# A change to a kernel

A Trainium2 kernel in raw Bass. Each change is traced through the code before it is run; then its result is given, and at the end why.

## The inputs

From the reference program:

~~~python
D_MODEL = 2048
BATCH = 1
SEQ = 256
DEPTH = 1
GDN_HEADS = 8
GDN_HEAD_DIM = 128
GDN_WIDTH = GDN_HEADS * GDN_HEAD_DIM
CONV_WIDTH = 4
GDN_CHUNK = 64
MOBA_HEADS = 8
MOBA_HEAD_DIM = 128
MOBA_WIDTH = MOBA_HEADS * MOBA_HEAD_DIM
MOBA_BLOCK = 256
MOBA_TOPK = 3
MOBA_QCHUNK = 128
NORM_EPS = 1e-6
NEG_INF = -1e30
SPLITS = (3 * GDN_WIDTH, GDN_WIDTH, GDN_HEADS, GDN_HEADS, 3 * MOBA_WIDTH, MOBA_WIDTH, D_MODEL, D_MODEL)
IN_WIDTH = 3 * GDN_WIDTH + GDN_WIDTH + 2 * GDN_HEADS + 3 * MOBA_WIDTH + MOBA_WIDTH + 2 * D_MODEL
D_MIX = D_MODEL
ROPE_THETA = 10000.0
RMS_EPS = 1e-6
NEG_INF_2 = -1e30
TINY = 1e-30
Q_BLOCK = 128
WIDTH_A = D_MIX // 2
HEAD_DIM_A = 128
N_HEADS_A = WIDTH_A // HEAD_DIM_A
N_KV_A = 2
GROUP_A = N_HEADS_A // N_KV_A
KV_A = N_KV_A * HEAD_DIM_A
CMP_BLOCK = 32
CMP_STRIDE = 16
CMP_HIDDEN = 256
SEL_BLOCK = 64
SEL_TOPK = 16
SEL_Q_CHUNK = 32
WIN_A = 512
FORCE_SCORE = 1e4
WIDTH_B = D_MIX - WIDTH_A
HEAD_DIM_B = 64
N_HEADS_B = WIDTH_B // HEAD_DIM_B
def setup_inputs(seed=0):
    out = dict(first_inputs(seed))
    for name, value in second_inputs(seed + 1).items():
        if name != "x":
            out[name + "_2"] = value
    return out
def setup_inputs(seed=0):
    import zlib
    import numpy as np
    out = dict(_drawn_inputs(seed))
    spreads = {}
    factors = {'cmp_k_w1_2': 3.62,
     'cmp_k_w2_2': 3.755,
     'cmp_k_pos_2': 8.0,
     'cmp_v_pos_2': 7.268,
     'sinks_2': 33.8,
     'norm_g_2': 8.0,
     'final_g_2': 32.793}
    for name, (base, spread) in spreads.items():
        noise = np.random.default_rng([zlib.crc32(name.encode()), seed]).standard_normal(out[name].shape)
        drawn = base * np.exp(spread * noise) if base else spread * noise
        out[name] = __import__('jax').numpy.asarray(drawn.astype(out[name].dtype))
    for name, factor in factors.items():
        out[name] = (out[name] * factor).astype(out[name].dtype)
    return out
~~~

## The kernel

This version passes the check below. Parts that the changes do not touch are left out, as marked.

~~~python
from contextlib import ExitStack
import numpy as np
import concourse.bass as bass
from concourse import mybir
F32 = mybir.dt.float32
F32R = mybir.dt.float32r
ALU = mybir.AluOpType
ACT = mybir.ActivationFunctionType
AXX = mybir.AxisListType.X
P = 128
SEQ = 256
NT = SEQ // P
D = 2048
KT = D // P
HEADS = 8
QUAD = 4
COLS = 512
PIECE_KT = 2
GDN_W = 1024
CONV = 4
# ... lines 21 to 44 left out
    def event(self, *key):
        self.n += self.step
        assert key not in self.seen, (self.name, key)
        self.seen[key] = self.n
        return self.sem, self.step
    def after(self, *key):
        if self.known is None:
            return self.sem, 1
        return self.sem, self.known[key]
# ... lines 54 to 59 left out
def groups():
# ... lines 61 to 68 left out
    for h in range(2):
        for n, part in enumerate("qk"):
# ... lines 71 to 79 left out
    for h in range(2):
        for n, part in enumerate("qk"):
# ... lines 82 to 118 left out
PIECES = []
END = {}
for _g, _group in enumerate(GROUPS):
    _own = [(_g, _k, _n, _i == 0, _i == len(_group.runs) - 1) for _i, (_k, _n) in enumerate(_group.runs)]
    if _group.kind == "cmp":
        _first = next(_m for _m, _piece in enumerate(PIECES) if GROUPS[_piece[0]].name == ("qb", 0))
        _turn = CMP_RUN + CMP_EVERY
        _first += CMP_EVERY + (0 if _group.name[1] == "k" else len(_own) // CMP_RUN * _turn)
        for _i, _piece in enumerate(_own):
# ... lines 128 to 130 left out
for _no, _piece in enumerate(PIECES):
    if _piece[4]:
        END[GROUPS[_piece[0]].name] = _no
TICKS = len(PIECES)
FULL = [_no for _no, _piece in enumerate(PIECES) if GROUPS[_piece[0]].kind != "cmp"]
FULL += range(TICKS, TICKS + 40)
LAST = 40
# ... lines 138 to 148 left out
    if tick == 0 or tick >= TICKS or tick not in FULL or tick == FINAL - 2 or -3 <= tick - BORDER <= 4:
        return None
    no = FULL[FULL.index(tick) + AHEAD]
    return no if no < TICKS else None
def conv_end(part, h):
    return END[("conv", part, h) if (part, h) == ("v", 1) else ("conv", part, h, 1)]
def plan():
    steps = [[] for _ in range(TICKS + LAST)]
    def at(tick, *step):
        steps[tick].append(step)
    for n in range(3, KT // 2):
        at(n - 2, "x_flip", n)
    for n in range(4):
        at((4, 5, 6, 6)[n], "sq1", n)
    at(6, "small_rows")
    at(7, "norm1")
    at(8, "r1_diag")
    at(10, "r1_row")
# ... lines 167 to 179 stand in the diff
        for part in "qk":
            for n in range(2):
                c = END[("conv", part, h, n)]
                at(c + 1, "raw_out", part, h, n)
                at(c + 2, "conv", part, h, n)
            at(c + 4, "conv_silu", part, h)
            at(c + 5, "conv_back", part, h)
            at(c + 7, "token_out", part, h)
        c = conv_end("v", h)
        if h == 0:
            at(END[("conv", "v", 0, 0)] + 1, "v_raw", 0, 0)
        at(c + 1, "v_raw", h, 1)
        at(c + 1, "v_shift", h)
        for n, later in enumerate(V_TICKS[h]):
            at(c + later, "v_tap", h, n)
        at(c + later + 1, "v_silu", h)
        at(c + later + 2 + h, "v_out", h)
    at(c + later + 1, "inv_zero")
    base = conv_end("v", 1) + 8
# ... lines 199 to 207 left out
    for h in range(2):
        for t in range(NT):
            s = base + 4 * h + 2 * t
            for n, step in enumerate(("lift", "pair_y", "pair_t", "join_y", "join_t")):
# ... lines 212 to 222 left out
    at(conv_end("v", 1) + 5, "z_norm", 0)
    at(conv_end("v", 1) + 25, "z_norm", 1)
# ... lines 225 to 248 left out
    for tick, ahead in ((-3, (-1, 1)), (-2, (0, 2)), (-1, (3,)), (0, (4,))):
        for n in ahead:
            if n == 4:
                at(c, "y_last", 1)
                at(c, "h2_hi", 1, 0)
                at(c, "h2_lo", 1, 0)
                at(c, "residual", 0, 1)
            at(c + tick, "split", c + n)
            if n == 3:
                at(c - 1, "h2_hi", 0, 0)
    at(c - 2, "y_last", 0)
# ... lines 260 to 266 left out
    at(c + 2, "h2_hi", 0, 1)
# ... lines 268 to 271 left out
    at(c + 2, "h2_hi", 1, 1)
# ... lines 273 to 276 left out
    at(c + 3, "split", c + 5)
    at(c + 3, "sq2", 0)
    at(c + 4, "h2_rows", 2)
    for t in range(NT):
        at(c + 4, "residual", 3, t)
    at(c + 4, "split", c + 6)
    at(c + 5, "sq2", 1)
    for t in range(NT):
        at(c + 5, "h2_flip", 3, t)
    at(c + 6, "h2_rows", 3)
    at(c + 6, "sq2", 2)
    at(c + 6, "sq2", 3)
# ... lines 289 to 318 left out
    for n, part in enumerate("kv"):
# ... lines 320 to 325 left out
    for m, name in enumerate((("zb", 0), ("zb", 1), ("za", 0), ("za", 1))):
# ... lines 327 to 335 left out
    at(FINAL - 3, "split", FINAL)
    at(FINAL - 2, "tail", 0)
    at(FINAL, "tail", 1)
    for tick in steps:
        tick.sort(key=lambda step: (step[0], step[-1]) not in (("att", 1), ("att", 2), ("catt", 2)))
    return steps
# ... lines 342 to 366 left out
def build(nc, known, ins, out):
    ctx = ExitStack()
    with ctx:
# ... lines 370 to 376 left out
        ctx.enter_context(nc.sbuf_tensor("arena", [P, (end - start) // 4 - 16], F32))
# ... lines 378 to 403 left out
        r1_row = place("r1_row", [P, SEQ], F32)
# ... lines 405 to 416 left out
        beta, g, gcum, ngcum, eg = (bit(NT * HEADS) for _ in range(5))
        k_v, k_low, k_beg = (bit(NT * HEADS) for _ in range(3))
# ... lines 419 to 424 left out
        cmx, cden, crden = bit(NT * HEADS), bit(NT * HEADS), bit(NT * HEADS)
        def tiles(ap, n):
            return ap.rearrange("p (t n) -> p t n", n=n)
        cursor[0] += (start - cursor[0]) % PHASE
        R0 = cursor[0]
        def arena(name, shape, dtype, kb):
            size = int(np.prod(shape[1:])) * 4
            assert R0 + kb * 1024 + size <= end, (name, kb, size, end - R0)
            return place(name, shape, dtype, R0 + int(kb * 1024))
        q_t = arena("q_t", [P, HEADS, SEQ], F32, 0)
        k_t = arena("k_t", [P, HEADS, SEQ], F32, 8)
        oa_hi = arena("oa_hi", [P, HEADS, SEQ], F32R, 0)
        oa_lo = arena("oa_lo", [P, HEADS, SEQ], F32R, 8)
        k_tok = arena("k_tok", [P, NT, HEADS, P], F32, 16)
        v_tok = arena("v_tok", [P, NT, HEADS, P], F32, 24)
        inv_t = arena("inv_t", [P, HEADS, NT, P], F32, 32)
        attn_t = arena("attn_t", [P, HEADS, NT, P], F32, 40)
# ... lines 442 to 447 stand in the diff
        small_block = arena("small_block", [2 * NT * 4 * QUAD, BLOCK, BLOCK], F32, 100)
        small_term = arena("small_term", [2 * NT * 4 * QUAD, BLOCK * BLOCK // 4], F32, 104)
        delta_u, delta_s, delta_r = (arena(f"delta_{n}", [P, QUAD, P], F32, 100 + 2 * i) for i, n in enumerate("usr"))
        delta_sq = arena("delta_sq", [P, NT, QUAD, P], F32, 100)
        raw = arena("raw", [P, QUAD, SEQ], F32, 48)
        cv = arena("cv", [P, QUAD, SEQ], F32, 52)
        v_late = [arena("v_raw", [P, NT, COLS], F32, 80)]
        v_late += [arena(f"v_late{j}", [P, NT, COLS], F32, kb) for j, kb in ((1, 32), (2, 36), (3, 84))]
        v_rows = arena("v_rows", [P, 2, CONV, COLS], F32, 64)
        sq = arena("sq", [P, NT, QUAD, P], F32, 60)
        x_in = arena("x_in", [P, NT, D], F32, 48)
        norm_rows = arena("norm_rows", [KT, P], F32, 64)
        norm_col = arena("norm_col", [P, KT], F32, 72)
        mzs = arena("mzs", [P, NT, HEADS, P], F32, 56)
        m_t = {"q": arena("mq_t", [P, HEADS, SEQ], F32, 64), "k": arena("mk_t", [P, HEADS, SEQ], F32, 72)}
        ob_hi = arena("ob_hi", [P, HEADS, SEQ], F32R, 64)
        ob_lo = arena("ob_lo", [P, HEADS, SEQ], F32R, 72)
# ... lines 465 to 485 left out
        kt2 = {n: arena(f"{n}_t", [P, 2, SEQ], F32, 8 + 2 * i) for i, n in enumerate(("kc", "vc", "ks", "kw"))}
        v2 = {n: arena(f"{n}_tok", [P, NT, 2, P], F32, 48 + 2 * i) for i, n in enumerate(("vs", "vw"))}
        kb_t = arena("kb_t", [P, 2, SEQ], F32, 52)
        vb = arena("vb", [P, NT, 2, 64], F32, 56)
        hs = {p: arena(f"hs_{p}", [P, 2, 2 * CMP_PAD], F32, 57 + 0.5 * i) for i, p in enumerate("kv")}
# ... lines 491 to 497 left out
        blk = {p: arena(f"blk_{p}", [P, CMP_L, 32], F32, 16 + 4 * i) for i, p in enumerate("kv")}
# ... lines 499 to 508 left out
        aux = ctx.enter_context(nc.psum_tensor("aux", [P, AUX, COLS], F32))
        block_scratch = [nc.dram_tensor(f"{n}_scratch", [4, NT, HEADS, BLOCK, BLOCK], F32, kind="Internal").ap()
                         for n in ("block", "solved")]
        g_scratch, k_scratch = (nc.dram_tensor(f"{n}_row_scratch", [NT * HEADS, P], F32, kind="Internal").ap()
# ... lines 513 to 532 left out
        pe_did = signal("pe_did")
        act_did = signal("act_did")
        dve_did = signal("dve_did")
        pool_did = signal("pool_did")
# ... lines 537 to 540 left out
        g_away, g_back = signal("g_away", 16), signal("g_back", 16)
        k_away, k_back = ([signal(f"k_{n}{h}", 16) for h in range(2)] for n in ("away", "back"))
# ... lines 543 to 603 left out
        def piece_source(no, col=None, cols=None):
            g, k0, n, _, _ = PIECES[no]
# ... lines 606 to 609 left out
            return w[k0 * P:(k0 + n) * P, col:col + cols].rearrange("(k p) c -> p k c", p=P)
# ... lines 611 to 622 left out
        def _(sp):
# ... lines 624 to 654 left out
            for n, (to, source) in enumerate(loads):
# ... lines 656 to 683 left out
                            P)).then_inc(*v_rows_ready[h].event(j))
                if 0 <= no - TABLES < len(tables):
                    to, source = tables[no - TABLES]
                    sp.dma_start(to, source).then_inc(*block2_rows.event(no - TABLES))
            store = out[0].rearrange("(t p) d -> p t d", p=P)
            for t in range(NT):
                for m in range(2):
                    cols = slice(m * COLS, (m + 1) * COLS)
                    sp.wait_ge(*dve_did.after("finish", t, m))
                    sp.dma_start(store[:, t, cols], y3[:, t, cols]).then_inc(*stored.event(t, m))
            sp.wait_ge(*stored.after(NT - 1, 1))
            sp.wait_ge(*stored_half.after(NT - 1))
        @block.gpsimd
        def _(pool):
            n_chain = [0]
            def link(ins_):
                n_chain[0] += 1
                ins_.then_inc(pool_chain, 1)
                pool.wait_ge(pool_chain, n_chain[0])
            link(pool.memset(half[:], -0.5))
            pool.memset(ones[:], 1.0).then_inc(*pool_did.event("ones"))
            v_late_ = {j: v_late[j] for j in range(1, CONV)}
            for j in v_late_:
                pool.memset(v_late_[j][0:CONV, 0], 0.0).then_inc(*pool_did.event("v_zero", j))
            def root(dst, src, scale, key):
                n = dst.shape[-1]
                link(pool.tensor_scalar(dst, src, scale, EPS, ALU.mult, ALU.add))
                pool.tensor_tensor(dst, dst, half[:, 0:n], ALU.pow).then_inc(*pool_did.event(*key))
            def norm1():
                pool.wait_ge(*dve_did.after("sum1"))
                root(r1, tot, 1.0 / D, ("r1",))
            def token_out(part, h):
                if part == "q":
                    pool.wait_ge(*dve_did.after("ssq", "q", h))
                    pool.tensor_scalar(q_eps[h], q_ssq[h], EPS / SCALE ** 2, EPS * EPS / SCALE ** 2, ALU.mult,
                                       ALU.add).then_inc(*pool_did.event("q_eps", h))
                if part == "k":
                    pool.wait_ge(*dve_did.after("ssq", "k", h))
                    root(k_r[h], k_ssq[h], 1.0, ("k_r", h))
            def k_scale(h):
                pool.wait_ge(*act_did.after("eg"))
                pool.wait_ge(*pool_did.after("k_r", h))
                r = tiles(k_r[h], QUAD)
                by_v, low, by_beg = (tiles(x, HEADS)[:, :, quad(h)] for x in (k_v, k_low, k_beg))
                link(pool.tensor_tensor(by_v, tiles(beta, HEADS)[:, :, quad(h)], r, ALU.mult))
                link(pool.tensor_tensor(low, by_v, r, ALU.mult))
                link(pool.tensor_tensor(by_beg, low, tiles(eg, HEADS)[:, :, quad(h)], ALU.mult))
                pool.tensor_scalar(low, low, -1.0, None, ALU.mult).then_inc(*pool_did.event("k_scale", h))
            def blocks_away(h, t):
                pool.wait_ge(*dve_did.after("tri", h, t))
                for b in range(4):
# ... lines 735 to 743 stand in the diff
                t, first = n // 2, n % 2 * QUAD
                pool.dma_start(g_row[:, t, first:first + QUAD].rearrange("p h c -> p (h c)"),
                               g_scratch[4 * n:4 * n + 4].rearrange("n p -> (n p)").partition_broadcast(P)).then_inc(
# ... lines 747 to 757 stand in the diff
                pool.wait_ge(*dve_did.after("v_tap", 0, 6))
                row = slice(t * HEADS + h * QUAD, t * HEADS + (h + 1) * QUAD)
                pool.dma_start(k_row[:, t, quad(h)].rearrange("p h c -> p (h c)"),
                               k_scratch[row].rearrange("n p -> (n p)").partition_broadcast(P)).then_inc(
                    *k_back[h].event(t))
            def v_shift(h):
                pool.wait_ge(*act_did.after("v_raw", h, 1))
                pool.wait_ge(*pool_did.after("v_zero", CONV - 1))
                for j in range(1, CONV):
                    if h:
                        pool.wait_ge(*dve_did.after("v_tap", 0, 6))
                    pool.dma_start(v_late[j][j:P], v_late[0][0:P - j]).then_inc(*v_shifted[j].event(h, 0))
                    pool.dma_start(v_late[j][0:j, 1], v_late[0][P - j:P, 0]).then_inc(*v_shifted[j].event(h, 1))
            def inv_zero():
                pool.wait_ge(*dve_did.after("v_tap", 1, 6))
                link(pool.memset(inv_t[:], 0.0))
            def solve():
# ... lines 775 to 792 left out
                last.then_inc(*pool_did.event("solved"))
                pool.wait_ge(*pool_did.after("solved"))
# ... lines 795 to 802 left out
            def delta_norm(h):
                pool.wait_ge(*dve_did.after("delta_ssq", h))
                pool.wait_ge(*pool_did.after("q_eps", h))
                link(pool.tensor_scalar(rnorm, ssq, 1.0 / P, None, ALU.mult))
                link(pool.tensor_tensor(rnorm, rnorm, q_eps[h], ALU.add))
                pool.tensor_tensor(rnorm, rnorm, half[:, 0:NT * QUAD], ALU.pow).then_inc(
                    *pool_did.event("delta_rnorm", h))
# ... lines 810 to 817 left out
            def y_last(t):
# ... lines 819 to 835 left out
            steps = {"token_out": token_out, "k_scale": k_scale, "delta_norm": delta_norm, "branch": branch, "blocks_away": blocks_away,
                     "solve": solve, "v_shift": v_shift, "inv_zero": inv_zero,
                     "g_rows": g_rows, "g_rows_back": g_rows_back, "k_rows": k_rows, "k_rows_back": k_rows_back,
                     "norm1": norm1, "norm2": norm2, "y_last": y_last, "residual": residual, "att": att, "tail": tail_}
            for tick in range(TICKS + LAST):
                for name, *args in PLAN[tick]:
                    if name in steps:
                        steps[name](*args)
        @block.scalar
        def _(act):
            n_chain = [0]
            def link(ins_):
                n_chain[0] += 1
                ins_.then_inc(act_chain, 1)
                act.wait_ge(act_chain, n_chain[0])
            def split(no):
# ... lines 852 to 855 left out
                act.activation(piece_flat(hi_w[slot], no), piece_flat(raw_w[no % RAW_SLOTS], no), ACT.Copy).then_inc(
# ... lines 857 to 861 left out
            def squares(sources, key):
                for m, (source, to) in enumerate(sources):
# ... lines 864 to 868 left out
            def flip(name, n, t):
# ... lines 870 to 873 left out
                    source = y_t[t][:]
                else:
                    act.wait_ge(*flip_filled.after(name, n, t))
                    source = aux[:, b].rearrange("p (k c) -> p k c", k=QUAD)
                act.activation(hi[:, quad(n), t * P:(t + 1) * P], source, ACT.Copy).then_inc(
                    *flip_hi.event(name, n, t))
            def x_hi(k):
                if k == 0:
                    act.wait_ge(*dve_did.after("norm_col"))
                act.wait_ge(*pe_did.after("x_flip", k))
                act.activation(x_split(h_hi, k), x_flipped(k), ACT.Copy, scale=norm_col[:, k:k + 1]).then_inc(
                    *act_did.event("x_hi", k))
            def x_flip(n):
                for k in range(2 * n, 2 * n + 2):
                    x_hi(k)
            def sq1(n):
                t = n % 2
                for m in range(n // 2 * 4, n // 2 * 4 + 4):
# ... lines 892 to 897 stand in the diff
                b3, a3 = tiles(ba, 16)[:, :, 0:HEADS], tiles(sp0, HEADS)
                act.activation(tiles(beta, HEADS), b3, ACT.Exp, scale=-1.0)
                act.activation(nexp, alog_row, ACT.Exp)
                link(act.activation(tiles(sp1, HEADS), a3, ACT.Abs))
                link(act.activation(sp1, sp1, ACT.Exp, scale=-1.0))
                act.activation(sp1, sp1, ACT.Ln, bias=1.0).then_inc(*act_did.event("softplus"))
            def exp_gcum():
                act.wait_ge(*dve_did.after("gcum"))
                act.activation(eg, gcum, ACT.Exp)
                act.activation(tail, tail, ACT.Exp).then_inc(*act_did.event("eg"))
            def raw_out(part, h, s):
                c = END[("conv", part, h, s)]
                act.wait_ge(*used.after(c))
                if (part, h) == ("q", 0):
                    act.wait_ge(*act_did.after("sq1", 3))
                else:
                    act.wait_ge(*dve_did.after("conv", *before_qk(part, h), s))
                    act.wait_ge(*act_did.after("tap", *before_qk(part, h), s))
                act.activation(raw[:, 2 * s:2 * s + 2], pairs_of(c)[:, :, 1], ACT.Copy).then_inc(
                    *act_did.event("half", "conv", part, h, s))
            def m_out(part, h, s):
# ... lines 919 to 923 left out
                act.activation(m_t[part][:, two(h, s)], pairs_of(c)[:, :, 1], ACT.Copy).then_inc(
                    *act_did.event("half", "moba", part, h, s))
            def conv(part, h, n):
# ... lines 927 to 930 left out
                for i in range(2 * n, 2 * n + 2):
                    tap = act.activation(cv[:, i], raw[:, i], ACT.Copy,
# ... lines 933 to 937 left out
            def v_raw(h, s):
# ... lines 939 to 946 left out
                scaled(v_late[0][:, :, cols], acc_of(c)[:, :, 0:width], r1, ACT.Copy, act_did.event("v_raw", h, s))
# ... lines 948 to 951 left out
            def token_out(part, h):
# ... lines 953 to 957 left out
                if part == "k":
                    act.activation(k_tok[:, 0, quad(h)], aux[:, 2].rearrange("p (i c) -> p i c", c=P),
                                   ACT.Copy).then_inc(*act_did.event("k_tok", h))
# ... lines 961 to 973 left out
            def delta(h, n):
                bank_to = {0: (0, delta_u), 1: (1, delta_s), 3: (1, delta_u)}
                if n in bank_to:
# ... lines 977 to 980 left out
                    act.activation(to[:], aux[:, b].rearrange("p (i c) -> p i c", c=P), ACT.Copy).then_inc(
# ... lines 982 to 985 left out
            def z_out(h):
                a = acc_of(END[("z", h)])
                act.wait_ge(*used.after(END[("z", h)]))
                if h == 0:
                    act.wait_ge(*pool_did.after("r1"))
# ... lines 991 to 994 left out
            def m_v_(h):
# ... lines 996 to 999 left out
                for t in range(NT):
                    i = act.activation(m_v[:, t, quad(h)], a[:, t].rearrange("p (i c) -> p i c", c=P), ACT.Copy,
# ... lines 1002 to 1010 left out
            def att(kind, h, t, n):
# ... lines 1012 to 1021 left out
                if n == 3:
# ... lines 1023 to 1028 left out
                    act.activation(att_p[:, 0:t + 1], aux[:, b:b + t + 1], ACT.Copy).then_inc(
# ... lines 1030 to 1043 left out
            def y_last(t):
# ... lines 1045 to 1049 left out
            def h2_hi_pair(k, t):
                for k in (k, k + 1):
                    last = act.activation(h_hi[:, k, t * P:(t + 1) * P], h2_flipped(k, t), ACT.Copy,
                                          scale=norm2_col[:, k:k + 1])
                last.then_inc(*act_did.event("h2_hi", k, t))
            def h2_hi(n, t):
# ... lines 1056 to 1058 left out
            def h2_rows(n):
# ... lines 1060 to 1063 left out
            def sq2(n):
# ... lines 1065 to 1067 left out
                squares([(x2[:, t, cols], sum2[:, t * 4 + n:t * 4 + n + 1]) for t in range(NT)], ("sq2", n))
            def head_gates():
                act.wait_ge(*dve_did.after("rope_read", "kvb", NT - 1))
                act.wait_ge(*pool_did.after("r2"))
# ... lines 1072 to 1075 left out
            def rope(*name):
# ... lines 1077 to 1088 left out
                for t in range(NT):
# ... lines 1090 to 1092 left out
                    i = act.activation(to[:, t], s, ACT.Copy, scale=r2[:, t:t + 1])
                i.then_inc(*act_did.event("values", *name))
            def rope_flip(*name):
                act.wait_ge(*pe_did.after("rope_flip", *name))
                s = aux[:, 0:2].rearrange("p b (i c) -> p (b i) c", c=SEQ)
                if name[0] in ("qa", "qb"):
# ... lines 1099 to 1102 left out
                    i = act.activation(to, s, ACT.Copy)
                elif name[0] == "kcv":
                    act.activation(kt2["kc"][:], s[:, 0:2], ACT.Copy)
                    i = act.activation(kt2["vc"][:], s[:, 2:4], ACT.Copy)
                elif name[0] == "kvb":
                    i = act.activation(kb_t[:], s[:, 0:2], ACT.Copy)
                else:
                    i = act.activation(kt2[name[0][0:2]][:], s[:, 0:2], ACT.Copy)
                i.then_inc(*act_did.event("rope_flip", *name))
            def cmp_rows_(part):
# ... lines 1113 to 1115 left out
                act.activation(cmp_rows[:], aux[:, 3, 0:256], ACT.Copy).then_inc(*act_did.event("cmp_rows", part))
# ... lines 1117 to 1120 left out
            def cmp_out(part):
                act.wait_ge(*pe_did.after("cmp_out", part))
                if part == "k":
                    i = act.activation(ck_t[:], aux[:, 2, 0:2 * CMP_PAD], ACT.Copy)
                else:
                    i = act.activation(cv_tok[:], aux[:, 2, 0:P], ACT.Copy)
                i.then_inc(*act_did.event("cmp_out", part))
            def catt(n):
                if n == 0:
                    act.wait_ge(*pe_did.after("att", "w", 0, 1, 4))
                    act.wait_ge(*pe_did.after("catt", 0))
                    act.activation(cs_t[:], aux[:, 0], ACT.Copy, scale=SCALE).then_inc(*act_did.event("cs_t"))
# ... lines 1133 to 1135 left out
                if n == 3:
                    act.wait_ge(*pe_did.after("catt", 3))
                    act.activation(cp_t[:], aux[:, 2], ACT.Copy).then_inc(*act_did.event("cp"))
# ... lines 1139 to 1152 left out
            def tail_(t):
# ... lines 1154 to 1156 left out
                act.wait_ge(*pool_did.after("r3", t))
                act.wait_ge(*dve_did.after("y3", 3, t))
                y = y3[:, t, D // 2:D]
                act.activation(y, y, ACT.Copy, scale=r3[:, t:t + 1]).then_inc(*act_did.event("finish", t))
                act.wait_ge(*act_did.after("finish", t))
                act.dma_start(out[0].rearrange("(t p) d -> p t d", p=P)[:, t, D // 2:D], y).then_inc(
                    *stored_half.event(t))
            act.dma_start(norm_rows[:], ins["pre_norm_w"][0].rearrange("(k p) -> k p", p=P)).then_inc(*row_ready.event(0))
            act.wait_ge(*pool_did.after("ones"))
            act.activation(junk[:, 0:1], ones[:, 0:1], ACT.Copy).then_inc(*act_did.event("table"))
            act.wait_ge(*act_did.after("table"))
            def early_split(no, k):
                act.wait_ge(*(raw_half if (no, k) == (0, 0) else raw_ready[no]).after(0 if no == 0 else no))
                act.activation(piece_view(hi_w[no], no)[:, k], piece_view(raw_w[no], no)[:, k], ACT.Copy).then_inc(
                    *hi_ready.event(no, k))
            for k in range(PIECE_KT):
                x_hi(k)
                early_split(0, k)
            for no in (1, 2):
# ... lines 1176 to 1182 stand in the diff
                     "m_v": m_v_, "mz_out": mz_out, "att": att, "flip": flip,
                     "gate_out": gate_out, "y_out": y_out, "head_gates": head_gates,
                     "rope": rope, "rope_flip": rope_flip, "cmp_rows": cmp_rows_,
                     "cmp_fold": cmp_fold, "cmp_out": cmp_out, "catt": catt,
                     "z2_out": z2_out, "y2_out": y2_out, "tail": tail_}
            for tick in range(TICKS + LAST):
                if split_at(tick) is not None:
                    split(split_at(tick))
                for name, *args in PLAN[tick]:
                    if name in steps:
                        steps[name](*args)
        @block.vector
        def _(dve):
            n_chain = [0]
            def link(ins_):
                n_chain[0] += 1
                ins_.then_inc(dve_chain, 1)
                dve.wait_ge(dve_chain, n_chain[0])
            def split(no):
# ... lines 1202 to 1219 left out
            def ba_():
                c = END[("conv", "v", 0, 0)]
                dve.wait_ge(*used.after(c))
                dve.wait_ge(*pool_did.after("r1"))
# ... lines 1224 to 1230 left out
            def gates():
                dve.wait_ge(*act_did.after("softplus"))
# ... lines 1233 to 1239 left out
            def gcum_():
                dve.wait_ge(*pe_did.after("gcum"))
                link(dve.tensor_copy(gcum, aux[:, 1, 0:NT * HEADS]))
                dve.tensor_scalar(ngcum, gcum, -1.0, None, ALU.mult)
                dve.tensor_tensor(tail, aux[:, 1, NT * HEADS:NT * HEADS + HEADS], gcum[:, 0:HEADS],
                                  ALU.subtract).then_inc(*dve_did.event("gcum"))
# ... lines 1246 to 1250 left out
            def x_flip(n):
                for k in range(2 * n, 2 * n + 2):
                    x_lo(k)
            def norm1():
                dve.wait_ge(*act_did.after("sq1", 3))
                dve.tensor_reduce(tot, tiles(sum1, 4), AXX, ALU.add).then_inc(*dve_did.event("sum1"))
            def small_rows():
                dve.wait_ge(*pe_did.after("small_rows"))
                dve.tensor_copy(conv_w[:].rearrange("p j i -> p (j i)"), aux[:, 0, 0:CONV * 24])
                dve.tensor_copy(pos["k"][:], aux[:, 1, 0:CMP_L])
                dve.tensor_copy(pos["v"][:], aux[:, 1, CMP_L:2 * CMP_L]).then_inc(*dve_did.event("small_rows"))
            def r1_diag_():
                dve.wait_ge(*pool_did.after("r1"))
# ... lines 1264 to 1266 left out
            def r1_row_():
                dve.wait_ge(*pe_did.after("r1_row"))
                dve.tensor_copy(r1_row[:], aux[:, 2, 0:SEQ]).then_inc(*dve_did.event("r1_row"))
# ... lines 1270 to 1274 left out
            def raw_out(part, h, s):
                to = raw[:, 2 * s:2 * s + 2]
                sum_pairs(to, ("conv", part, h, s), ("raw_sum", part, h, s))
                if (part, h, s) == ("q", 0, 0):
                    dve.wait_ge(*dve_did.after("r1_row"))
                dve.tensor_tensor(to, to, over_heads(r1_row[:], 2), ALU.mult).then_inc(
                    *dve_did.event("raw_out", part, h, s))
            def m_out(part, h, s):
# ... lines 1283 to 1285 left out
                dve.tensor_tensor(to, to, over_heads(r1_row[:], 2), ALU.mult).then_inc(*dve_did.event(*key))
# ... lines 1287 to 1297 left out
            def v_tap(h, n):
                v = v_tok[:, :, quad(h)].rearrange("p t i c -> p t (i c)")
                j = (0, 3, 3, 1, 1, 2, 2)[n]
                row = over_heads(v_rows[:, h, CONV - 1 - j], NT)
                if n == 0:
                    dve.wait_ge(*act_did.after("v_raw", h, 1))
                    dve.wait_ge(*v_rows_ready[h].after(CONV - 1))
                    last = dve.tensor_tensor(v, v_late[0][:], row, ALU.mult)
                elif n % 2:
                    dve.wait_ge(*v_shifted[j].after(h, 1))
                    last = dve.tensor_tensor(v_late[j][:], v_late[j][:], row, ALU.mult)
# ... lines 1309 to 1312 left out
            def v_out(h):
                dve.wait_ge(*act_did.after("v_silu", h))
                dve.wait_ge(*pool_did.after("k_scale", h))
# ... lines 1316 to 1324 left out
            def tri(h, t):
# ... lines 1326 to 1334 left out
                if t == 0:
                    dve.wait_ge(*pool_did.after("k_scale", h))
                dve.tensor_tensor(attn_t[:, quad(h), t], aux[:, 2].rearrange("p (i c) -> p i c", c=P), low_t[h][t][:],
                                  ALU.mult)
                for i in range(QUAD):
                    o = t * HEADS + h * QUAD + i
                    last = dve.scalar_tensor_tensor(c["wide"][:, i], aux[:, 1, i * P:(i + 1) * P], k_low[:, o:o + 1],
# ... lines 1342 to 1401 left out
            def delta_gate(h):
                dve.wait_ge(*pool_did.after("delta_rnorm", h))
# ... lines 1404 to 1506 left out
            def y_last(t):
# ... lines 1508 to 1514 left out
            def residual(n, t):
                dve.wait_ge(*pool_did.after("ry", t))
# ... lines 1517 to 1520 left out
            def h2_lo_pair(k, t):
                dve.wait_ge(*act_did.after("h2_hi", k + 1, t))
# ... lines 1523 to 1529 left out
            def h2_rows(n):
# ... lines 1531 to 1537 left out
            def norm2():
                dve.wait_ge(*act_did.after("sq2", 3))
                dve.tensor_reduce(tot, tiles(sum2, 4), AXX, ALU.add).then_inc(*dve_did.event("sum2"))
            def rope_tables():
                dve.wait_ge(*pool_did.after("r2"))
# ... lines 1543 to 1638 left out
            def tail_(t):
# ... lines 1640 to 1652 left out
                dve.wait_ge(*pool_did.after("r3", t))
# ... lines 1654 to 1668 left out
            for no in (1, 2):
                x_flip(no)
                for k in range(PIECE_KT):
                    early_split(no, k)
            steps = {"x_flip": x_flip, "norm1": norm1, "r1_diag": r1_diag_, "small_rows": small_rows,
                     "norm2": norm2, "ba": ba_, "gates": gates,
                     "gcum": gcum_, "r1_row": r1_row_, "raw_out": raw_out, "m_out": m_out, "conv": conv,
# ... lines 1676 to 1679 left out
                     "branch": branch, "y_out": y_out, "y_last": y_last, "y_rest": y_rest, "residual": residual, "h2_lo": h2_lo, "h2_rows": h2_rows, "split": split,
                     "norm2_col": norm2_col_, "rope_tables": rope_tables, "rope": rope,
                     "blocks": blocks, "catt": catt, "y_gate": y_gate, "y2_out": y2_out, "tail": tail_}
            for tick in range(TICKS + LAST):
                if split_at(tick) is not None:
                    split(split_at(tick))
                for name, *args in PLAN[tick]:
                    if name in steps:
                        steps[name](*args)
        @block.tensor
        def _(pe):
            held = {b: () for b in range(AUX)}
            def take(b, *readers):
                for s, *key in held[b]:
                    pe.wait_ge(*s.after(*key))
                held[b] = readers
            def turn(to, source):
                return pe.transpose(to, source, ident[0:source.shape[0], 0:source.shape[0]])
# ... lines 1698 to 1734 left out
            def half_products(no, t):
                g_, k0, n, first, last = PIECES[no]
# ... lines 1737 to 1741 left out
                if group.lhs != "h2" and (group.lhs, k0 // 4) not in filled:
                    filled.add((group.lhs, k0 // 4))
                    for t_ in range(NT):
                        pe.wait_ge(*flip_lo.after(group.lhs, k0 // 4, t_))
                pe.wait_ge(*lo_ready.after(no))
                for k in range(n):
                    if group.lhs == "h2":
                        h2_split(k0 + k, t)
                    at = (slice(None), k0 + k, slice(t * P, (t + 1) * P))
                    for m, (x, w) in enumerate(((x_hi, hi), (x_hi, lo), (x_lo, hi))):
# ... lines 1752 to 1759 left out
            def products(no):
                g_, k0, n, first, last = PIECES[no]
# ... lines 1762 to 1765 left out
                if group.kind == "cmp":
                    if first:
                        take(3, (act_did, "cmp_rows", group.name[1]))
# ... lines 1769 to 1771 left out
                    for k in range(n):
                        i = pe.matmul(aux[32 * k:32 * (k + 1), 3, 0:256], blk[group.name[1]][:, k0 + k], w[:, k],
# ... lines 1774 to 1780 left out
                for k in range(k0, k0 + n):
# ... lines 1782 to 1793 left out
                if group.kind == "pairs":
                    for c in range(2):
                        for k in range(n):
                            cols, x = slice(c * P, (c + 1) * P), h_both[:, :, k0 + k]
# ... lines 1798 to 1803 left out
                for t in range(NT):
                    for k in range(n):
                        at = (slice(None), k0 + k, slice(t * P, (t + 1) * P))
                        for m, (x, w) in enumerate(((x_hi, hi), (x_hi, lo), (x_lo, hi))):
# ... lines 1808 to 1810 left out
            def flip(name, n, t):
                b = flip_bank(name, n, t)
                if gated_flip(name, n):
                    take(b, (dve_did, "y_t", n, t))
                else:
                    take(b, (flip_hi, name, n, t), (flip_lo, name, n, t))
# ... lines 1817 to 1827 left out
                for i in range(QUAD):
                    last = turn(aux[:, b, i * P:(i + 1) * P], s[:, i * P:(i + 1) * P])
                last.then_inc(*flip_filled.event(name, n, t))
            def h2_flip(n, t):
                pe.wait_ge(*dve_did.after("x2", n, t))
                for k in range(4 * n, 4 * n + 4):
                    if k % 2 == 0:
                        take(2 * (n if n < 2 else t) + k // 2 % 2, (dve_did, "h2_lo", k + 1, t))
                    last = turn(h2_flipped(k, t), x2[:, t, k * P:(k + 1) * P])
                last.then_inc(*pe_did.event("h2_flip", n, t))
            def norm2_col_():
                take(0, (dve_did, "norm2_col"))
                pe.wait_ge(*norm2_ready.after(0))
                turn(aux[:, 0, 0:KT], norm2_rows[:]).then_inc(*pe_did.event("norm2_col"))
            def x_flip(n):
                pe.wait_ge(*x_ready[n].after(0))
                for k in range(2 * n, 2 * n + 2):
                    take(k % AUX, (dve_did, "x_lo", k))
# ... lines 1846 to 1851 stand in the diff
                pe.wait_ge(*pool_did.after("ones"))
                pe.matmul(aux[:, 1, 0:NT * HEADS], upto[:], g, start=True, stop=True)
                pe.matmul(aux[:, 1, NT * HEADS:NT * HEADS + HEADS], ones[:], g[:, 0:HEADS], start=True,
                          stop=True).then_inc(*pe_did.event("gcum"))
            def conv_back(part, h):
                reader = {"q": (act_did, "sq", "q", h), "k": (act_did, "k_tok", h)}
                for b in (2, 3):
                    take(b, reader[part])
                pe.wait_ge(*act_did.after("silu", part, h))
                for t in range(NT):
                    for i in range(QUAD):
                        last = turn(aux[:, 2 + t, i * P:(i + 1) * P], silu_of(part, h)[:, i, t * P:(t + 1) * P])
                last.then_inc(*pe_did.event("conv_back", part, h))
            def gram(h, t):
                take(1, (dve_did, "tri_turned", h, t))
                take(2, (dve_did, "tri", h, t))
                for part in "qk":
                    pe.wait_ge(*act_did.after("silu", part, h))
# ... lines 1870 to 1874 left out
            def pair_y(h, t):
                for m in range(2):
                    take(m, (dve_did, "pair_y", h, t))
# ... lines 1878 to 1883 left out
            def pair_t(h, t):
                for m in range(2):
                    take(2 + m, (dve_did, "pair_t", h, t))
# ... lines 1887 to 1896 left out
            def join_y(h, t):
                take(2, (dve_did, "join_y", h, t))
# ... lines 1899 to 1903 left out
            def join_t(h, t):
                take(0, (dve_did, "join_t", h, t))
# ... lines 1906 to 1910 left out
            def delta(h, n):
                readers = {0: [(0, act_did, 0)], 1: [(1, act_did, 1), (2, dve_did, 1)],
                           2: [(3, dve_did, 2), (0, dve_did, 2)], 3: [(1, act_did, 3)], 4: [(2, dve_did, 4)]}
                for b, s, m in readers[n]:
                    take(b, (s, "delta", h, m))
# ... lines 1916 to 1940 left out
            def att(kind, h, t, n):
                k = (t + 1) * P
                tok = slice(t * P, (t + 1) * P)
                if n == 0:
                    for b in range(2):
                        take(b, (dve_did, "max", kind, h, t))
# ... lines 1947 to 1967 left out
                elif n == 3:
                    for b in range(t + 1):
                        take(att_bank(kind) + b, (act_did, "att_p", kind, h, t))
                    pe.wait_ge(*act_did.after("exp", kind, h, t))
                    for b in range(t + 1):
                        for i in range(QUAD):
                            o = i * k + b * P
                            last = turn(aux[:, att_bank(kind) + b, i * P:(i + 1) * P], att_s[:, o:o + P])
                elif n == 4:
                    take(2, (flip_source, "ob", h, t) if kind == "m" else (dve_did, "att", kind, h, t))
# ... lines 1978 to 1998 left out
            def rope_flip(*name):
                for b in (0, 1):
                    take(b, (act_did, "rope_flip", *name))
# ... lines 2002 to 2005 left out
                for i in range(2 if name[0] in ("ksv", "kwv", "kvb") else QUAD):
                    for t in range(NT):
                        o = i % 2 * SEQ + t * P
                        last = turn(aux[:, i // 2, o:o + P], rot[2][:, t, i * P:(i + 1) * P])
                last.then_inc(*pe_did.event("rope_flip", *name))
            def cmp_fold(part):
                take(2, (act_did, "hs", part))
# ... lines 2013 to 2017 left out
            def cmp_out(part):
                take(2, (act_did, "cmp_out", part))
# ... lines 2020 to 2031 left out
            def catt(n):
                if n == 0:
                    take(0, (act_did, "cs_t"))
# ... lines 2035 to 2042 left out
                elif n == 1:
                    take(1, (dve_did, "cmax"))
                    pe.wait_ge(*act_did.after("cs_t"))
                    for i in range(QUAD):
                        last = turn(aux[:, 1, i * P:(i + 1) * P], cs_t[:, i * P:(i + 1) * P])
                elif n == 3:
                    take(2, (act_did, "cp"))
                    pe.wait_ge(*dve_did.after("cprob"))
                    for i in range(QUAD):
                        last = turn(aux[:, 2, i * P:(i + 1) * P], cs[:, i * P:(i + 1) * P])
                elif n == 4:
                    for b in range(AUX):
                        take(b, (dve_did, "catt", b // 2))
# ... lines 2056 to 2065 left out
            def r1_row_():
                take(2, (dve_did, "r1_row"))
                pe.wait_ge(*dve_did.after("r1_diag"))
                pe.wait_ge(*pool_did.after("ones"))
                pe.matmul(aux[:, 2, 0:SEQ], ones[:], r1_diag[:].rearrange("p t c -> p (t c)"), start=True,
                          stop=True).then_inc(*pe_did.event("r1_row"))
            def small_rows():
                for b in (0, 1):
                    take(b, (dve_did, "small_rows"))
                pe.wait_ge(*rows_ready.after(2))
                turn(aux[:, 0, 0:96], rows_in[0:96, 0])
                turn(aux[:, 1, 0:64], rows_in[0:64, 1]).then_inc(*pe_did.event("small_rows"))
# ... lines 2078 to 2080 left out
            def early_products(no):
                hi, lo = (piece_view(w[no], no) for w in (hi_w, lo_w))
                for k in range(PIECE_KT):
                    row = no * PIECE_KT + k
                    pe.wait_ge(*act_did.after("x_hi", row))
                    pe.wait_ge(*hi_ready.after(no, k))
                    for m, (x, w) in enumerate(((h_hi, hi), (h_lo, hi), (h_hi, lo))):
                        if m == 1:
                            pe.wait_ge(*dve_did.after("x_lo", row))
                        if m == 2:
                            pe.wait_ge(*(lo_ready.after(no) if k else dve_did.after("lo_half", no)))
                        for t in range(NT):
                            i = pe.matmul(acc[:, 0, t], x[:, row, t * P:(t + 1) * P], w[:, k],
                                          start=row == 0 and m == 0, stop=False)
                    if row == 0:
                        x_flip(1)
                i.then_inc(*used.event(no))
                if no == 0:
                    x_flip(2)
            pe.wait_ge(*pool_did.after("ones"))
            warm(6)
            pe.wait_ge(*ident_ready.after(0))
            take(3, (dve_did, "norm_col"))
            pe.wait_ge(*row_ready.after(0))
# ... lines 2105 to 2111 stand in the diff
                     "att": att, "flip": flip, "rope_flip": rope_flip,
                     "cmp_fold": cmp_fold, "cmp_out": cmp_out, "catt": catt}
            for tick in range(TICKS + LAST):
                if tick - BORDER in HALVES:
                    for ahead, t in HALVES[tick - BORDER]:
                        half_products(BORDER + ahead, t)
                elif tick - FINAL in TAIL:
                    for ahead, t in TAIL[tick - FINAL]:
                        half_products(FINAL + ahead, t)
                elif tick < 3:
                    early_products(tick)
                elif tick < TICKS:
                    products(tick)
                for name, *args in PLAN[tick]:
                    if name in steps:
                        steps[name](*args)
        return {"signals": {n: s.seen for n, s in signals.items()}}
INPUTS = ["x", "pre_norm_w", "w_in", "conv_w", "a_log", "dt_bias", "gdn_norm_w", "w_branch_a", "w_branch_b", "w_out",
# ... lines 2130 to 2145 left out
~~~

## The check

Each version is built for the chip and then run in the instruction-level simulator with its race detector on. The run must end, and the outputs must be finite and agree with the reference within bounds. A version can fail by a data race, a semaphore race, a deadlock, NaN or inf, wrong values, a read of memory that it has not written, or a refusal by the build. The simulator fills memory that was never written with NaN and refuses most reads of bytes that still belong to an earlier tile. The race detector takes semaphore waits and drains, with what follows from them, as order. Queue order serves between TensorE's matmuls and transposes, except in the row-tile case below; on another engine it does not order a compute instruction's write after an earlier compute instruction's read, whatever the distance. It also counts as data races, when nothing orders them, two engines on one PSUM bank and 32-partition quadrant, reads included; two matmuls from different row tiles of one tiling mode into one bank and quadrant; and two Pool instructions in which different Q7 cores both read or both write the same 16 partitions, the cores being counted from each operand's start partition. A wait on an engine's compute instruction covers its earlier compute instructions. Most reads of SBUF or PSUM bytes last written under another tensor's name are refused, padding included.

## Change 1, to the kernel above

~~~diff
--- before.py
+++ after.py
@@ -167,13 +167,15 @@
     at(10, "z_out", 0)
     for n, step in enumerate(("ba", "softplus", "gates", "gcum", "exp_gcum")):
         at(END[("conv", "v", 0, 0)] + 1 + n, step)
-    at(conv_end("v", 0) + 2, "g_rows")
+    at(conv_end("v", 0) + 2, "turn_rows", "g")
+    at(conv_end("v", 0) + 3, "g_rows")
     for n in range(4):
         at(conv_end("v", 0) + 8 + 2 * n, "g_rows_back", n, conv_end("v", 0) + 8 + 2 * n)
     for h in range(2):
         at(conv_end("k", h) + (13, 8)[h], "k_scale", h)
     for h, (away, back) in enumerate(((16, 22), (2, 9))):
-        at(conv_end("v", h) + away, "k_rows", h, conv_end("v", h) + away)
+        at(conv_end("v", h) + away, "turn_rows", f"k{h}")
+        at(conv_end("v", h) + away + 1, "k_rows", h, conv_end("v", h) + away + 1)
         for t in range(NT):
             at(conv_end("v", h) + back + t, "k_rows_back", h, t, conv_end("v", h) + back + t)
     for h in range(2):
@@ -442,6 +444,7 @@
         chain = [{n: arena(f"{n}{t}", [P, QUAD, P], F32, 48 + 8 * t + 2 * i)
                   for i, n in enumerate(("low_m", "inv", "wide"))} for t in range(NT)]
         g_row = arena("g_row", [P, NT, HEADS, P], F32, 100)
+        turned = {n: arena(f"turned_{n}", [NT * HEADS, P], F32, 46 + 0.5 * i) for i, n in enumerate(("g", "k0", "k1"))}
         k_row = arena("k_row", [P, NT, HEADS, P], F32, 64)
         low_t = [[arena(f"low_t{h}{t}", [P, QUAD, P], F32, (54 + 8 * t, 96 + 2 * t)[h]) for t in range(NT)]
                  for h in range(2)]
@@ -735,9 +738,8 @@
                     pool.dma_start(block_scratch[0][b, t, quad(h)].rearrange("i r c -> r i c"),
                                    diagonal_block(chain[t]["wide"], b)).then_inc(*blocks_out[h][t].event(b))
             def g_rows():
-                pool.wait_ge(*dve_did.after("gcum"))
-                pool.dma_start(g_scratch.rearrange("n p -> p n"), gcum, allow_slow_non_contiguous=True).then_inc(
-                    *g_away.event(0))
+                pool.wait_ge(*act_did.after("turn_rows", "g"))
+                pool.dma_start(g_scratch, turned["g"][:]).then_inc(*g_away.event(0))
             def g_rows_back(n, no):
                 pool.wait_ge(*lo_ready.after(no))
                 pool.wait_ge(*g_away.after(0))
@@ -747,11 +749,10 @@
                     *g_back.event(n))
             def k_rows(h, no):
                 pool.wait_ge(*lo_ready.after(no))
-                pool.wait_ge(*pool_did.after("k_scale", h))
+                pool.wait_ge(*act_did.after("turn_rows", f"k{h}"))
                 for t in range(NT):
                     row = slice(t * HEADS + h * QUAD, t * HEADS + (h + 1) * QUAD)
-                    pool.dma_start(k_scratch[row].rearrange("n p -> p n"), k_low[:, row],
-                                   allow_slow_non_contiguous=True).then_inc(*k_away[h].event(t))
+                    pool.dma_start(k_scratch[row], turned[f"k{h}"][row]).then_inc(*k_away[h].event(t))
             def k_rows_back(h, t, no):
                 pool.wait_ge(*lo_ready.after(no))
                 pool.wait_ge(*k_away[h].after(NT - 1))
@@ -892,6 +893,10 @@
                     act.wait_ge(*x_ready[m].after(0))
                 squares([(x_in[:, t, c * COLS:(c + 1) * COLS], sum1[:, t * 4 + c:t * 4 + c + 1])
                          for c in range(n // 2 * 2, n // 2 * 2 + 2)], ("sq1", n))
+            def turn_rows(name):
+                act.wait_ge(*pe_did.after("turn_rows", name))
+                act.activation(turned[name][:], aux[0:NT * HEADS, 0, 0:P], ACT.Copy).then_inc(
+                    *act_did.event("turn_rows", name))
             def softplus():
                 act.wait_ge(*dve_did.after("ba"))
                 act.wait_ge(*const_ready.after(2))
@@ -1176,7 +1181,7 @@
                 x_flip(no)
                 for k in range(PIECE_KT):
                     early_split(no, k)
-            steps = {"x_flip": x_flip, "sq1": sq1, "softplus": softplus, "exp_gcum": exp_gcum, "sq2": sq2, "split": split, "y_last": y_last, "h2_hi": h2_hi, "h2_rows": h2_rows,
+            steps = {"x_flip": x_flip, "sq1": sq1, "softplus": softplus, "turn_rows": turn_rows, "exp_gcum": exp_gcum, "sq2": sq2, "split": split, "y_last": y_last, "h2_hi": h2_hi, "h2_rows": h2_rows,
                      "raw_out": raw_out, "m_out": m_out, "conv": conv, "conv_silu": conv_silu, "v_raw": v_raw, "v_silu": v_silu,
                      "token_out": token_out, "decay": decay,
                      "delta": delta, "delta_norm": delta_norm, "z_out": z_out,
@@ -1846,6 +1851,14 @@
                     for t in range(NT):
                         last = turn(x_flipped(k)[:, t], x_in[:, t, k * P:(k + 1) * P])
                     last.then_inc(*pe_did.event("x_flip", k))
+            def turn_rows(name):
+                take(0, (act_did, "turn_rows", name))
+                if name == "g":
+                    pe.wait_ge(*dve_did.after("gcum"))
+                else:
+                    pe.wait_ge(*pool_did.after("k_scale", int(name[1])))
+                turn(aux[0:NT * HEADS, 0, 0:P], gcum if name == "g" else k_low).then_inc(
+                    *pe_did.event("turn_rows", name))
             def gcum_():
                 take(1, (dve_did, "gcum"))
                 pe.wait_ge(*dve_did.after("g"))
@@ -2105,7 +2118,7 @@
             turn(aux[:, 3, 0:KT], norm_rows[:]).then_inc(*pe_did.event("norm_col"))
             x_flip(0)
             warm(2)
-            steps = {"small_rows": small_rows, "gcum": gcum_, "r1_row": r1_row_, "x_flip": x_flip,
+            steps = {"small_rows": small_rows, "gcum": gcum_, "turn_rows": turn_rows, "r1_row": r1_row_, "x_flip": x_flip,
                      "conv_back": conv_back, "h2_flip": h2_flip, "norm2_col": norm2_col_,
                      "gram": gram, "pair_y": pair_y, "pair_t": pair_t,
                      "join_y": join_y, "join_t": join_t, "delta": delta,
~~~

### Trace

1. The hunks, in diff order.
 - Plan: `turn_rows "g"` at v0+2 (v0 = `conv_end("v", 0)`), with `g_rows` moved to v0+3. `turn_rows "k0"` at v0+16 and `k_rows` at v0+17; `turn_rows "k1"` at v1+2 and `k_rows` at v1+3.
 - Arena: three tiles `turned_g`, `turned_k0`, `turned_k1`, each [16, 128] F32, at 46, 46.5 and 47 KB.
 - Pool `g_rows`: waits on ACT's `turn_rows g` and stores `turned["g"]` contiguously.
 - Pool `k_rows`: waits on ACT's `turn_rows k{h}` and stores rows of `turned["k{h}"]`.
 - ACT `turn_rows`: copies `aux[0:16, 0, 0:128]` to the tile and increments `act_did`.
 - The ACT steps table gains the name.
 - PE `turn_rows`: takes bank 0, waits on `gcum` or `k_scale`, and transposes `gcum` or `k_low`.
 - The PE steps table gains the name.

2. Layout of the stores. `gcum` is [128, 16] with column t*8+head. Its transpose is [16, 128] with row t*8+head. The old DMA wrote `g_scratch.rearrange("n p -> p n")` from `gcum`, so scratch[n, p] = gcum[p, n]. The new one writes scratch[n, p] = turned[n, p], which is the same. For k, h=0 uses rows 0:4 and 8:12, and h=1 uses rows 4:8 and 12:16, on both sides. The layout is preserved.

3. Operand rules. `turn` uses `ident[0:128, 0:128]`. The source is F32 in SBUF and the output is 16 partitions × 512 B, inside one 2 KiB bank starting at partition 0. ACT may read PSUM and write SBUF. The DMAs touch SBUF and DRAM only. Nothing here is illegal.

4. Bank 0 order. `take(0, (act_did, "turn_rows", name))` makes PE wait for the bank's former readers and records the new one. The next `take(0, …)` waits for ACT's copy. ACT reads after `pe_did.after("turn_rows", name)`. No PE/ACT overlap in bank 0 arises from this pair.

5. Can PE block for ever? For g, PE waits on DVE `gcum`. That step stands at END[("conv","v",0,0)]+4, and Pool formerly waited on it at v0+2. PE must issue its own `gcum_` first. If v0+2 came before that tick, PE would block itself. The group layout is left out, but a second v group lies between, and a group spans several pieces; the printed lines show no cycle. For k, `k_scale` already preceded `k_rows` on Pool's own queue at v0+16 and v1+2, or Pool would have waited on itself. Same-tick placement on another engine is harmless.

6. Semaphores. Event keys ("turn_rows", "g"), "k0" and "k1" are each used once on `pe_did` and once on `act_did`. `g_away.event(0)` and `k_away[h].event(t)` are unchanged. Two `k_away[h]` increments share one semaphore, and the reader waits for NT-1, the full count. The counts hold.

7. What does the transpose read for k0? The source is `k_low` whole: `gcum if name == "g" else k_low`, all 16 columns. The only wait is `pool_did.after("k_scale", 0)`. `k_scale(0)` writes `tiles(x, HEADS)[:, :, quad(h)]`, which is columns 0–3 and 8–11. Columns 4–7 and 12–15 are written only by `k_scale(1)`. The old DMA read `k_low[:, row]`, only the four written columns, so this read is new.

8. Has `k_scale(1)` run by then? It stands at END k1+8, while `turn_rows k0` stands at v0+16. `k_scale(1)` waits for `k_r(1)`, which needs `ssq("k", 1)`, which comes after the k1 group's convolution and `conv_back`. Pool's own `k_rows(0)` had to follow `k_scale(0)` at k0+13, so k0 ends by about v0+3. For h=1 the same reasoning gives k1 ending by about v1-6. The group order is left out, but separate h=0 and h=1 round trips (back at v0+22 and at v1+9) only make sense if h=1's scale comes later. On that placing, half the columns of `k_low` are unwritten when PE reads them.

9. Could something else have filled them? `k_low` comes from `bit(NT * HEADS)`. The printed Pool memsets cover `half`, `ones`, `v_late` and later `inv_t`; none covers `k_low`. The allocator lines are left out and no printed line initialises it. The bytes would be NaN fill. PE would move them to rows 4–7 and 12–15 of the PSUM output, and ACT would copy all 16 rows. The DMA takes only rows 0:4 and 8:12, so the final outputs need not contain NaN; the fault is the read itself.

10. Is the same place a race? `k_scale(1)` later writes those columns. It depends through `ssq("k", 1)` on PE's `conv_back("k", 1)`. If that follows the turn in PE's program, a wait on it covers PE's earlier read. So on that schedule the pair is ordered, and the unwritten read remains.

11. The k1 read: by then both halves are written, since `k_scale(1)` follows `k_scale(0)` on Pool and PE waits for it. For g, `gcum` is fully copied from `aux[:, 1, 0:16]` and waited for. Both are sound.

12. The place in the arena. `attn_t` spans 40–48 KB with 1 KB per head and 512 B per t. `turned_g` is head 6 t=0, `turned_k0` is head 6 t=1, and `turned_k1` at 47 KB is head 7 t=0. `tri(0, t)` writes heads 0–3, which is disjoint. `tri(1, 0)` writes heads 4–7 at t=0, so it overlaps `turned_k1`. Its printed cross-engine wait is `k_scale(1)`, which is before the turn and before the DMA. Whether a left-out wait on `k_back[1]` or the plan orders it cannot be seen. This is a possible race, and it comes later than the k0 turn.

13. Weighing. The k0 turn reads eight columns of `k_low` that only `k_scale(1)` writes, with no wait for that step, and it is met first. The `attn_t` overlap with `turned_k1` is second and depends on unseen lines. The forecast is a refusal for reading never-written memory, with NaN on the way as the nearest alternative label.

Verdict before the run: it reads memory that it has not written, or goes out of bounds (chance of passing: 13 in 100).

### Result

The version produced NaN or inf.

~~~text
NonfiniteError: aux has 1024 nan elements, 50%
~~~

## Trying a fix

Steps 7 to 9 found it: the `k0` turn reads all sixteen `k_low` columns with eight unwritten, giving 8 × 128 = 1024 NaN in `aux`, half of 16 × 128. A repair must turn only that half's columns. Step 12's overlap of `turned_k1` is removed too.

~~~diff
--- before.py
+++ after.py
@@ -445,5 +445,7 @@
                   for i, n in enumerate(("low_m", "inv", "wide"))} for t in range(NT)]
         g_row = arena("g_row", [P, NT, HEADS, P], F32, 100)
-        turned = {n: arena(f"turned_{n}", [NT * HEADS, P], F32, 46 + 0.5 * i) for i, n in enumerate(("g", "k0", "k1"))}
+        turned = {"g": arena("turned_g", [NT * HEADS, P], F32, 46)}
+        for h in range(2):
+            turned[f"k{h}"] = arena(f"turned_k{h}", [QUAD, NT * P], F32, (46.5, 66)[h])
         k_row = arena("k_row", [P, NT, HEADS, P], F32, 64)
         low_t = [[arena(f"low_t{h}{t}", [P, QUAD, P], F32, (54 + 8 * t, 96 + 2 * t)[h]) for t in range(NT)]
@@ -753,5 +755,5 @@
                 for t in range(NT):
                     row = slice(t * HEADS + h * QUAD, t * HEADS + (h + 1) * QUAD)
-                    pool.dma_start(k_scratch[row], turned[f"k{h}"][row]).then_inc(*k_away[h].event(t))
+                    pool.dma_start(k_scratch[row], turned[f"k{h}"][:, t * P:(t + 1) * P]).then_inc(*k_away[h].event(t))
             def k_rows_back(h, t, no):
                 pool.wait_ge(*lo_ready.after(no))
@@ -896,5 +898,8 @@
             def turn_rows(name):
                 act.wait_ge(*pe_did.after("turn_rows", name))
-                act.activation(turned[name][:], aux[0:NT * HEADS, 0, 0:P], ACT.Copy).then_inc(
+                if name == "k1":
+                    act.wait_ge(*dve_did.after("v_tap", 0, 6))
+                rows, cols = (NT * HEADS, P) if name == "g" else (QUAD, NT * P)
+                act.activation(turned[name][:], aux[0:rows, 0, 0:cols], ACT.Copy).then_inc(
                     *act_did.event("turn_rows", name))
             def softplus():
@@ -1856,8 +1861,12 @@
                 if name == "g":
                     pe.wait_ge(*dve_did.after("gcum"))
+                    last = turn(aux[0:NT * HEADS, 0, 0:P], gcum)
                 else:
-                    pe.wait_ge(*pool_did.after("k_scale", int(name[1])))
-                turn(aux[0:NT * HEADS, 0, 0:P], gcum if name == "g" else k_low).then_inc(
-                    *pe_did.event("turn_rows", name))
+                    h = int(name[1])
+                    pe.wait_ge(*pool_did.after("k_scale", h))
+                    for t in range(NT):
+                        first = t * HEADS + h * QUAD
+                        last = turn(aux[0:QUAD, 0, t * P:(t + 1) * P], k_low[:, first:first + QUAD])
+                last.then_inc(*pe_did.event("turn_rows", name))
             def gcum_():
                 take(1, (dve_did, "gcum"))
~~~

Each turn now reads only columns its `k_scale` wrote, so no NaN enters `aux`. `turned_k1` lies in the `k_row` half for h=1: ACT waits for `v_tap` 0, 6, and `k_rows_back` overwrites it only after `k_away[1]`. `turned_k0` grows to 1 KB and still shares `attn_t` with later heads; its order against `tri(1, t)` likely follows from Pool's waits before `k_scale(1)`. Left-out arena tiles are the main remaining risk. Chance of passing: 71 in 100.

The patched version passed the check.

The run confirms that turning only the written columns removes the NaN; the patched version was not run on a chip. The patch cures the fault, at the price of two transposes per half; the ACT wait for `v_tap` 0, 6 comes from the move of `turned_k1`, not from the cure. "Each turn now reads only columns its `k_scale` wrote" holds for `k0` and `k1`; the `g` turn reads `gcum`, which DVE writes. "A repair must turn only that half's columns" is too strong: a turn ordered after both `k_scale` steps would also read written columns. The move of `turned_k1` was not tested alone. The order of `turned_k0` against `tri(1, t)` was guessed from left-out lines.

## Why change 1 failed

The deciding rule, that memory never written holds NaN in the simulator, comes from the check's text. Before the change the DMA read `k_low[:, row]`, only the columns that its own half's `k_scale` had written, so the wait for that one step was enough.

On a chip this is harmless by the code: a transpose keeps each source column in its own output row, and `k_rows` stores only rows 0:4 and 8:12 of `turned["k0"]`. Not run on a chip.

The trace in hindsight. Step 7 decided it, with step 9 naming the rows that held the NaN. Step 13's "a refusal for reading never-written memory" is false: the run stopped on NaN found in `aux`, after the read was allowed. Step 12 is incomplete where it names only `turned_k1`: `tri(1, 0)` writes heads 4–7 at t=0, which covers `turned_g` at 46 KB as well, and `tri(1, 1)` covers `turned_k0` at 46.5 KB. The patched version moves only `turned_k1` out of `attn_t`; it keeps the other two overlaps, with a larger `turned_k0`, and passed in the simulator. Step 8's placing of `k_scale(1)` after the turn was inferred from left-out group order; the 50% confirms it. Step 10's order rested on that guess too and stays unsettled, since in the patched version the `k0` turn no longer reads the columns that `k_scale(1)` writes. Step 5's doubt about a cycle is closed in the simulator by the pass.

To carry over. When a per-half DMA of selected columns is replaced by a transpose of the whole tile, check that every column of that tile has been written by a step ordered before the transpose, and that any later write to those columns is ordered after it; or transpose only the selected columns.
